# A change to a kernel

A Trainium2 kernel in raw Bass. Each change is traced through the code before it is run; then its result is given, and at the end why.

## The inputs

From the reference program:

~~~python
D_MODEL = 1024
BATCH = 1
SEQ = 512
DEPTH = 1
MIX_WIDTH = D_MODEL
SSM_WIDTH = MIX_WIDTH // 2
ATTN_WIDTH = MIX_WIDTH - SSM_WIDTH
SSM_GROUP = 16
SSM_GROUPS = SSM_WIDTH // SSM_GROUP
SSM_STATE = 64
HEAD_DIM = 64
N_HEADS = ATTN_WIDTH // HEAD_DIM
IDX_HEADS = 8
IDX_DIM = 64
TOPK_MAX = 256
QBLOCK = 32
NUM_BUCKETS = 32
MAX_DISTANCE = 128
EPS = 1e-6
DT_MIN = 1e-3
DT_MAX = 1e-1
SPLITS = (SSM_WIDTH, SSM_WIDTH, ATTN_WIDTH, ATTN_WIDTH, ATTN_WIDTH, ATTN_WIDTH,
          IDX_HEADS * IDX_DIM, IDX_DIM, IDX_HEADS)
IN_WIDTH = 2 * SSM_WIDTH + 4 * ATTN_WIDTH + IDX_HEADS * IDX_DIM + IDX_DIM + IDX_HEADS
POOL_WINDOWS = (2, 4, 8, 16)
N_POOL_GROUPS = len(POOL_WINDOWS)
POOL_GROUP = D_MODEL // 8
POOL_WIDTH = POOL_GROUP * N_POOL_GROUPS
N_HEADS_2 = D_MODEL // HEAD_DIM
N_KV_GROUPS = 2
HEADS_PER_GROUP = N_HEADS_2 // N_KV_GROUPS
ATTN_WIDTH_2 = N_HEADS_2 * HEAD_DIM
N_NSA_BRANCHES = 3
KV_WIDTH = N_NSA_BRANCHES * 2 * N_KV_GROUPS * HEAD_DIM
CMP_BLOCK = 32
def setup_inputs(seed=0):
    out = dict(first_inputs(seed))
    for name, value in second_inputs(seed + 1).items():
        if name != "x":
            out[name + "_2"] = value
    return out
def setup_inputs(seed=0):
    import zlib
    import numpy as np
    out = dict(_drawn_inputs(seed))
    spreads = {}
    factors = {'rel_bias': 4.714,
     'norm_g': 7.694,
     'b_ada': 8.0,
     'q_gain': 8.0,
     'k_gain': 8.0,
     'a_re': 64.0,
     'a_im': 64.0,
     'log_dt': 64.0,
     'b_re': 64.0,
     'b_im': 64.0,
     'c_re': 64.0,
     'c_im': 64.0,
     'w_glu': 3.007,
     'b_glu': 64.0,
     'q_norm_w_2': 38.002,
     'k_norm_w_2': 42.723,
     'cmp_b1_2': 64.0,
     'conv_b_2': 33.856,
     'attn_norm_w_2': 4.286,
     'pool_scale_2': 8.0,
     'cmp_pos_2': 5.92,
     'cmp_w1_2': 3.41,
     'ffn_norm_w_2': 8.0}
    for name, (base, spread) in spreads.items():
        noise = np.random.default_rng([zlib.crc32(name.encode()), seed]).standard_normal(out[name].shape)
        drawn = base * np.exp(spread * noise) if base else spread * noise
        out[name] = __import__('jax').numpy.asarray(drawn.astype(out[name].dtype))
    for name, factor in factors.items():
        out[name] = (out[name] * factor).astype(out[name].dtype)
    return out
~~~

## The kernel

This version passes the check below. Parts that the changes do not touch are left out, as marked.

~~~python
import math
from contextlib import ExitStack
import numpy as np
import concourse.bass as bass
from concourse import mybir
S = 512
D = 1024
KT = D // 128
TT = S // 128
NEG = -1.0e30
TAKEN = -3.0e38
EPS = 1e-6
TOPK = min(256, S // 4)
# ... lines 14 to 19 left out
NCMP = (S - 32) // 16 + 1
DFF = 2752
FT = -(-DFF // 128)
SQ2PI = math.sqrt(2.0 / math.pi)
def program(nc, x, c, rel_bias, norm_g, w_ada, b_ada, w_in, q_gain, k_gain, a_re, a_im, log_dt,
# ... lines 25 to 34 left out
    with ctx:
# ... lines 36 to 38 left out
        arena = ctx.enter_context(nc.sbuf_tensor("arena", [128, ARENA], f32))
# ... lines 40 to 55 left out
        xrow = z.take(4096, TT, D)
        hT = z.take(4096, KT, S)
# ... lines 58 to 64 left out
        colv = z.take(64)
# ... lines 66 to 68 left out
        stat = z.take(192)
# ... lines 70 to 73 left out
        BASE = z.at
# ... lines 75 to 85 left out
        wi = z.take(32, TT, 8)
        score = z.take(2048, TT, S)
        reluq = z.take(1024, 2, S)
        row = z.take(2048, TT, 512)
# ... lines 90 to 152 left out
        oT2 = z.take(4096, 8, S)
        mg = z.take(4096, TT, D)
# ... lines 155 to 164 left out
        mT = hT
        z = Zone(BASE)
        aT = z.take(FT * 512, FT, S)
        fc = z.take(4 * 512, 2, 2, 512)
        ft = z.take(2 * 512, 2, 512)
        xn3 = arena[:, BASE:BASE + 4096].rearrange("p (a b) -> p a b", a=TT)
# ... lines 171 to 174 left out
        def name_proj(*names):
            for n in names:
                b = len(PROJ) % 4
                PROJ[n], PBANK[n], PUSE[n] = len(PROJ), b, uses[b]
                uses[b] += 1
        def name_aux(*names, banks=None):
            for n in names:
                b = 4 + len(AUX) % 4 if banks is None else banks
                AUX[n], ABANK[n], AUSE[n] = len(AUX), b, uses[b]
                uses[b] += 1
        def name_fill(*names, banks=7):
            for n in names:
                FILL[n], FBANK[n], FUSE[n] = len(FILL), banks, uses[banks]
                uses[banks] += 1
        def four(name):
            return [(name, t) for t in range(TT)]
        def ssm_names(q):
            return [("k", q, 0), ("k", q, 1), ("z", q, 0), ("z", q, 1)]
        def rel_names(hp):
            return [("rel", i, h) for i in range(1, TT) for h in (2 * hp, 2 * hp + 1)]
# ... lines 195 to 202 stand in the diff
        before_sub1 = list(uses)
        for n in range(NS1 + 3):
            if 0 <= n - 2 < NS1:
                for e in range(2):
                    name_aux(("pt", n - 2, e), banks=4 + e)
            if 0 <= n - 3 < NS1:
                name_aux(("pv", n - 3), banks=6)
        FILL1_TILES = [("gate", 0), ("gate", 1)] + four("glu")
# ... lines 211 to 235 left out
        for n in range(NS2 + 3):
            if 0 <= n - 2 < NS2:
                for e in range(2):
                    name_aux(("pt2", n - 2, e), banks=4 + e)
            if 0 <= n - 3 < NS2 and (n - 3) % 2:
                name_aux(("pv2", (n - 3) // 2), banks=6)
        FILL_TILES = four("yp1") + four("m10") + four("m11")
# ... lines 243 to 245 left out
        FILL_TO = [round(sum(per_sub[:n + 1])) for n in range(NS2)]
        assert FILL_TO[-1] == len(FILL_MM)
        def fill_ends(n):
# ... lines 249 to 261 stand in the diff
            return bank[PBANK[name]]
        def abank(name):
            return bank[ABANK[name]]
        def fbank(name):
            return bank[FBANK[name]]
        def proj_ready(eng, name):
            eng.wait_ge(proj_done, PROJ[name] + 1)
        def aux_ready(eng, name):
            eng.wait_ge(aux_done, AUX[name] + 1)
# ... lines 271 to 274 left out
        def aux_out(eng, name):
            eng.wait_ge(bank_free[ABANK[name]], AUSE[name] + 1)
# ... lines 277 to 280 left out
        def afree(name):
            return bank_free[ABANK[name]]
# ... lines 283 to 295 left out
        for name, c0 in (("k", 1536), ("v", 2048), ("q", 1024), ("z", 512), ("az", 2560)):
# ... lines 297 to 304 left out
        def wchunk(name, last, w, kt, c0, n=512):
# ... lines 306 to 316 left out
        for name, c0 in (("m10", OFF_MG + 1024), ("m11", OFF_MG + 1536)):
# ... lines 318 to 320 left out
        wchunk("ya1", ("ya1", 3), w_attn_br_2, KT, 512)
        wchunk("wo0", ("wo0", 3), w_o_2, KT, 0)
        wchunk("wo1", ("wo1", 3), w_o_2, KT, 512)
        for J in range(FT // 2):
            n = 256 if J < FT // 2 - 1 else 192
            chunk(("f", J), ("proj", ("fv", 2 * J + 1)), KT, 512,
                  [(0, n, lambda J=J, n=n: cols_of(w_up_2, 0, KT, 256 * J, 256 * J + n)),
# ... lines 328 to 334 stand in the diff
                    parts = [("down", a, None)]
                chunk(("d", a, b), last, 8 if b < 2 else 6, 512, parts)
        slot_full = [sem("slot0_full"), sem("slot1_full")]
        CH, count = {}, [0, 0]
        for n, (name, last, kt, cols, parts) in enumerate(CHUNKS):
            if name == "u":
                CH[name] = (0, 0, kt, cols)
                continue
            count[n % 2] += 16 * (2 if parts[0][0] == "down" else len(parts))
            CH[name] = (n % 2, count[n % 2], kt, cols)
        def weights(eng, name):
            s, full, kt, n = CH[name]
# ... lines 347 to 359 left out
        tables_done = sem("tables_done")
# ... lines 361 to 373 left out
        vec_step = sem("vec_step")
# ... lines 375 to 380 left out
        root_done = sem("root_done")
        xn_done = sem("xn_done")
# ... lines 383 to 449 left out
        mg_done = sem("mg_done")
        x2_done = sem("x2_done")
# ... lines 452 to 454 left out
        act_done = sem("act_done")
# ... lines 456 to 474 left out
        CV_C, CV_G, CV_ADA, CV_G2, CV_GF, CV_SKIP, CV_BGLU, CV_PS, CV_B1 = 0, 8, 16, 32, 40, 48, 52, 56, 60
        CV_GQ, CV_GK = 62, 63
        @block.sync
        def _(sp_):
# ... lines 479 to 488 left out
            for t in range(TT):
                sp_.dma_start(xrow[:, t, :], x[0, 128 * t:128 * t + 128, :]).then_inc(x_in[t], 16)
# ... lines 491 to 513 left out
            def ssm_swap(q):
                aux_out(sp_, ("v", q))
                for r, o in ((0, 64), (64, 0)):
                    sp_.dma_start(Vs[r:r + 64, :, :], Vb[o:o + 64, :, :]).then_inc(v_swapped, 16)
                sp_.wait_ge(scan_done, q + 1)
                w1 = g1[:, 0:512].rearrange("p (a b) -> p a b", a=QG)
                for r, o in ((0, 64), (64, 0)):
                    sp_.dma_start(Vs[r:r + 64, :, :], w1[o:o + 64, :, :]).then_inc(w_swapped, 16)
# ... lines 522 to 530 left out
            for n, (name, last, kt, cols, parts) in enumerate(CHUNKS):
# ... lines 532 to 543 left out
                if name == "v":
                    ssm_spread(0)
                    ssm_swap(0)
                if name == "q":
                    ssm_swap(1)
                    ssm_spread(1)
                    ssm_back(0)
                if name == "z":
                    ssm_back(1)
                    ssm_spread(2)
                    ssm_swap(2)
# ... lines 555 to 562 stand in the diff
                    sp_.dma_start(w3, cols_of(w_in_2, 0, KT, OFF_KV, OFF_KV + 512)).then_inc(kv1_in, 16)
                if n >= 2:
                    kind, res = CHUNKS[n - 2][1]
                    if kind == "used":
                        sp_.wait_ge(chunk_used, res)
                    elif kind == "aux":
                        sp_.wait_ge(aux_done, AUX[res] + 1)
                    elif kind == "fill":
                        fill_ready(sp_, res)
                    else:
                        sp_.wait_ge(proj_done, PROJ[res] + 1)
# ... lines 574 to 584 left out
            for n in range(8):
                a, t = n // 4, n % 4
                sp_.wait_ge(x3_done, n + 1)
                sp_.dma_start(out[0, 128 * t:128 * t + 128, 512 * a:512 * a + 512],
                              xrow[:, t, 512 * a:512 * a + 512]).then_inc(out_done, 16)
            sp_.wait_ge(out_done, 128)
        @block.tensor
        def _(pe):
            seen = [0, 0]
            def begin_aux(name):
# ... lines 595 to 599 left out
            def begin_proj(name):
                assert PROJ[name] == seen[1], (name, PROJ[name], seen)
                seen[1] += 1
                if PUSE[name]:
                    pe.wait_ge(bank_free[PBANK[name]], PUSE[name])
                return bank[PBANK[name]]
            def one_rows(name, t, chunk_name, act, n=512):
                w = weights(pe, chunk_name)
                kt = w.shape[1]
                ps = begin_proj((name, t))
                for k in range(kt):
                    mm = pe.matmul(ps[:, 0:n], act[:, k, 128 * t:128 * t + 128], w[:, k, 0:n],
                                   start=(k == 0), stop=(k == kt - 1))
                mm.then_inc(proj_done, 1)
            def one_cols(name, j, chunk_name, act):
                w = weights(pe, chunk_name)
                kt = w.shape[1]
# ... lines 617 to 620 left out
                mm.then_inc(proj_done, 1)
            def proj_rows(name, chunk_name, act, n=512):
                for t in range(TT):
                    one_rows(name, t, chunk_name, act, n)
# ... lines 625 to 627 left out
            def turn(name, blocks, eye=None):
                ps = begin_aux(name)
                at = 0
                for b in blocks:
                    p, f = b.shape[0], int(np.prod(b.shape[1:]))
                    mm = pe.transpose(ps[0:f, at:at + p], b, ident[0:p, 0:p] if eye is None else eye)
                    at += p
                mm.then_inc(aux_done, 1)
# ... lines 636 to 642 left out
            def x_turns(key, src, ready):
                pe.wait_ge(*ready)
                for k in range(KT):
                    turn((key, k), [src[:, t, 128 * k:128 * k + 128] for t in range(TT)])
# ... lines 647 to 672 left out
            for a in range(2):
# ... lines 674 to 676 left out
                mm.then_inc(aux_done, 1)
# ... lines 678 to 680 left out
            for name, c0, n in (("rb", 0, 512), ("rb2", 512, 128)):
                pe.matmul(begin_aux(name)[0:8, 0:n], rb_in[0:33, :], onehot[0:33, c0:c0 + n],
                          start=True, stop=True).then_inc(aux_done, 1)
# ... lines 684 to 692 left out
            def ssm_taps(q):
# ... lines 694 to 696 left out
                for a in range(2):
# ... lines 698 to 702 left out
                    mm.then_inc(aux_done, 1)
# ... lines 704 to 707 left out
            def ssm_kernels(q):
                ssm_taps(q)
                ssm_inputs(q)
            def ssm_chunks(q):
                pe.wait_ge(U_in, 16 * L)
                aux_out(pe, ("z", q, 0))
                aux_out(pe, ("z", q, 1))
                ps = begin_aux(("v", q))
                for g in range(QG):
                    mm = pe.matmul(ps[:, NCH * g:NCH * g + NCH], Wn[:, g, :], U[:, QG * q + g, :],
                                   start=True, stop=True)
                mm.then_inc(aux_done, 1)
            def ssm_out(q):
                pe.wait_ge(t_in, 16 * L * (q + 1))
                pe.wait_ge(s_done, q + 1)
                ps = begin_aux(("y", q))
                for g in range(QG):
                    pe.matmul(ps[:, NCH * g:NCH * g + NCH], Tm[:, g, :], U[:, QG * q + g, :],
                              start=True, stop=False)
                    mm = pe.matmul(ps[:, NCH * g + 1:NCH * g + NCH],
                                   CLs[q % 2][:, g, 1:L + 1, :].rearrange("p a b -> p (a b)"), Vb[:, g, 0:NCH - 1],
                                   start=False, stop=True)
                mm.then_inc(aux_done, 1)
            def rels(hp):
                for i in range(1, TT):
                    n = 128 * (i + 1)
                    for h in (2 * hp, 2 * hp + 1):
                        r = 64 * (h % 2)
                        pe.matmul(begin_aux(("rel", i, h))[:, 0:n], qiT[r:r + 64, hp, 128 * i:128 * i + 128],
                                  kiT[r:r + 64, 0:n], start=True, stop=True).then_inc(aux_done, 1)
# ... lines 738 to 741 left out
            mm.then_inc(proj_done, 1)
# ... lines 743 to 745 left out
            turn("wi", [wiT[:, 128 * t:128 * t + 128] for t in range(TT)], ident[64:72, 64:72])
            one_cols("qi", 1, "qi", hT)
            ssm_chunks(0)
# ... lines 749 to 751 left out
            one_cols("qi", 2, "qi", hT)
            proj_out(pe, ("qi", 1))
            rels(1)
# ... lines 755 to 766 stand in the diff
            one_rows("v", 0, "v", hT)
            ssm_out(1)
            one_rows("v", 1, "v", hT)
            ssm_kernels(2)
            one_rows("v", 2, "v", hT)
            ssm_chunks(2)
            pe.wait_ge(knorm_done, TT)
            for m in range(4):
                turn(("kt", m), [row[:, t, 128 * m:128 * m + 128] for t in range(TT)])
            one_rows("v", 3, "v", hT)
# ... lines 777 to 786 stand in the diff
            for m in range(4):
                turn(("qt", m), [row[:, t, 128 * m:128 * m + 128] for t in range(TT)])
            ssm_out(3)
# ... lines 790 to 792 left out
            def pair_scores(n):
                i, p = SUB1[n]
                for e in range(2):
                    r = slice(64 * e, 64 * e + 64)
# ... lines 797 to 805 left out
            def pair_values(n):
# ... lines 807 to 815 left out
                mm.then_inc(aux_done, 1)
            def pair_fill(n):
                for key, k in FILL1_MM[2 * n:2 * n + 2]:
# ... lines 819 to 827 left out
                    s_, _, kt, cols = CH[key if kind == "gate" else "glu"]
# ... lines 829 to 849 left out
            def row_turn(key, src, t, ready):
                pe.wait_ge(*ready)
                for a in range(2):
                    turn((key, t, a), [src[:, t, 128 * k:128 * k + 128] for k in range(4 * a, 4 * a + 4)])
            for t in range(TT):
                for j in range(2):
# ... lines 856 to 861 left out
                    mm.then_inc(proj_done, 1)
# ... lines 863 to 944 left out
            for i in range(TT + 1):
                if i < TT:
                    for odd in range(2):
# ... lines 948 to 953 left out
                        mm.then_inc(aux_done, 1)
# ... lines 955 to 973 left out
            def sub_values(n):
# ... lines 975 to 991 left out
                else:
                    assert AUX[key] == seen[0], (key, seen)
                    seen[0] += 1
                    mm.then_inc(aux_done, 1)
            def sub_fill(n):
                for m in range(FILL_TO[n - 1] if n else 0, FILL_TO[n]):
# ... lines 998 to 1002 left out
                    s_, _, kt, cols = CH[key[0]]
# ... lines 1004 to 1010 left out
            for i in range(TT):
                aux_out(pe, ("cp", i))
            for n in range(NS2 + 3):
# ... lines 1014 to 1017 left out
                    sub_turn(n - 2)
                if 0 <= n - 3 < NS2:
# ... lines 1020 to 1059 stand in the diff
        def _(act):
            step = Steps(act, act_step)
            for a, src in ((0, a_re), (1, a_im)):
# ... lines 1063 to 1067 left out
            act.activation(silc[:, 8:16], abank("ccol")[:, 0:8], ACT.Tanh, scale=0.5).then_inc(act_tanhc, 1)
            aux_ready(act, "lam")
            act.activation(sp[:, 2:4, :], abank("lam")[:, 0:64].rearrange("p (a b) -> p a b", a=2), ACT.Copy)\
               .then_inc(afree("lam"), 1)
            for t in range(TT):
# ... lines 1073 to 1075 left out
                act.activation(sqx, xrow[:, t, :], ACT.Square, accum_out=stat[:, t:t + 1]).then_inc(sq_done, 1)
            for t in range(TT):
                act.wait_ge(root_done, t + 1)
                act.activation(xrow[:, t, :], xrow[:, t, :], ACT.Copy, scale=stat[:, t:t + 1]).then_inc(xn_done, 1)
# ... lines 1080 to 1083 left out
            for k in range(KT):
                aux_ready(act, ("x", k))
                act.activation(hT[:, k, :], abank(("x", k))[:, :], ACT.Copy).then_inc(afree(("x", k)), 1)
            for k in range(0, KT, 2):
                aux_out(act, ("x", k))
            for name, dst, top_scale in (("c1", X1, 1.0), ("c2", X2, -1.0)):
# ... lines 1090 to 1092 left out
                ins.then_inc(afree(name), 1)
            for a, dst in enumerate((bre, bim)):
                aux_ready(act, f"bt{a}")
                act.activation(dst, abank(f"bt{a}")[:, :].rearrange("p (i g) -> p g i", g=G), ACT.Copy)\
                   .then_inc(afree(f"bt{a}"), 1)
            for name, c0, n in (("rb", 0, 512), ("rb2", 512, 128)):
                aux_ready(act, name)
                act.activation(rb_row[0:8, c0:c0 + n], abank(name)[0:8, 0:n], ACT.Copy).then_inc(afree(name), 1)
# ... lines 1101 to 1114 left out
            def ssm_taps(q):
                for a in range(2):
# ... lines 1117 to 1121 left out
                    act.activation(Kx[0:GC, 4 * a:4 * a + 4, 112:240],
                                   abank(("k", q, a))[0:GC, :].rearrange("p (a b) -> p a b", a=4),
                                   ACT.Copy).then_inc(afree(("k", q, a)), 1)
            def ssm_inputs(q):
                for a in range(2):
                    aux_ready(act, ("z", q, a))
                    act.activation(Wn[:, 4 * a:4 * a + 4, :],
                                   abank(("z", q, a))[:, :].rearrange("p (a b) -> p a b", a=4),
                                   ACT.Copy).then_inc(afree(("z", q, a)), 1)
            def ssm_kernels(q):
                ssm_taps(q)
                ssm_inputs(q)
            def ssm_chunks(q):
                aux_ready(act, ("v", q))
                if q:
                    act.wait_ge(aux_done, AUX[("y", q - 1)] + 1)
                act.activation(Vb, abank(("v", q))[:, :].rearrange("p (a b) -> p a b", a=QG),
                               ACT.Copy).then_inc(afree(("v", q)), 1)
            def ssm_out(q):
                aux_ready(act, ("y", q))
                if q:
                    act.wait_ge(y_saved, 16 * L * q)
                act.activation(Yq[q], abank(("y", q))[:, :].rearrange("p (a b) -> p a b", a=QG),
                               ACT.Copy).then_inc(afree(("y", q)), 1)
            for j in range(4):
                proj_ready(act, ("u", j))
                act.activation(u[:, j, :].rearrange("p (s c) -> p s c", s=L),
                               pbank(("u", j))[:, :].rearrange("p (c s) -> p s c", s=L),
                               ACT.Copy).then_inc(pfree(("u", j)), 1)
            def qi_in(j):
                proj_ready(act, ("qi", j))
                act.activation(qiT[:, j, :], pbank(("qi", j))[:, :], ACT.Copy).then_inc(pfree(("qi", j)), 1)
# ... lines 1154 to 1156 left out
            act.activation(wiT, pbank("ki")[64:72, :], ACT.Copy).then_inc(pfree("ki"), 1)
            def rows_in_(name, dst, ts=range(TT)):
                for t in ts:
                    proj_ready(act, (name, t))
                    act.activation(dst[:, t, :], pbank((name, t))[:, :], ACT.Copy)\
                       .then_inc(pfree((name, t)), 1)
            def columns_in(name, dst, gain=1.0):
                for m in range(4):
                    aux_ready(act, (name, m))
                    act.activation(dst[:, m, :], abank((name, m))[:, :], ACT.Copy, scale=gain)\
                       .then_inc(afree((name, m)), 1)
            def az_in(t):
                proj_ready(act, ("az", t))
                act.activation(az[:, t, :], pbank(("az", t))[:, :], ACT.Tanh, scale=0.5).then_inc(az_tanh, 1)
            def z_in(j):
                proj_ready(act, ("z", j))
                act.activation(sz[:, j, :].rearrange("p (s c) -> p s c", s=L),
                               pbank(("z", j))[:, :].rearrange("p (c s) -> p s c", s=L),
                               ACT.Tanh, scale=0.5).then_inc(sz_tanh, 1)
            def rels(hp):
                for i in range(1, TT):
                    n = 128 * (i + 1)
                    for h in (2 * hp, 2 * hp + 1):
# ... lines 1180 to 1183 left out
                        act.activation(reluq[:, m % 2, 0:n], abank(("rel", i, h))[:, 0:n], ACT.Relu)\
                           .then_inc(afree(("rel", i, h)), 1)
            def gelu_tanh(j):
                act.wait_ge(y_skip, j + 1)
                act.activation(gt[:, j % 2, :], gt[:, j % 2, :], ACT.Tanh, scale=SQ2PI * 0.044715).then_inc(y_tanh, 1)
            qi_in(0)
            ssm_kernels(0)
            aux_ready(act, "wi")
            act.activation(wi, abank("wi")[:, 0:32].rearrange("p (a b) -> p a b", a=TT), ACT.Copy,
                           scale=8 ** -0.5).then_inc(afree("wi"), 1)
            qi_in(1)
            ssm_chunks(0)
            rels(0)
            qi_in(2)
# ... lines 1198 to 1208 stand in the diff
            ssm_out(1)
            rows_in_("v", v1, (1,))
            ssm_kernels(2)
            rows_in_("v", v1, (2,))
            ssm_chunks(2)
            act.wait_ge(gbias_done, 1)
            columns_in("kt", kT, colv[:, CV_GK:CV_GK + 1])
# ... lines 1216 to 1228 stand in the diff
            z_in(1)
            act.wait_ge(y_saved, 16 * L * 3)
            columns_in("qt", qT, colv[:, CV_GQ:CV_GQ + 1])
            ssm_out(3)
# ... lines 1233 to 1249 left out
            def pair_turned(n):
# ... lines 1251 to 1253 left out
                for e in range(2):
                    aux_ready(act, ("pt", n, e))
                    act.activation(pT[:, n % 2, e, 0:128 * (i + 1)], abank(("pt", n, e))[:, 0:128 * (i + 1)],
                                   ACT.Copy).then_inc(afree(("pt", n, e)), 1)
            for n in range(NS1 + 2):
# ... lines 1259 to 1262 left out
                if n < NS1:
                    for kind, j in fill1_ends(n):
                        if kind == "glu":
                            fill_ready(act, ("glu", j))
                            if j >= 2:
# ... lines 1268 to 1278 stand in the diff
                    act.activation(dst[:, m, :], abank((key, m))[:, :], ACT.Copy).then_inc(afree((key, m)), 1)
            act.wait_ge(x1_done, 2 * TT)
            act.dma_start(posr[0:32, :], cmp_pos_2[0].rearrange("a (k p) d -> (a k) (p d)", p=2)).then_inc(small_in, 16)
# ... lines 1282 to 1284 left out
            for t in range(TT):
                proj_ready(act, ("kv1", t))
                act.activation(kvr[:, t, 0:384], pbank(("kv1", t))[:, 0:384], ACT.Copy)
                act.activation(vs2[:, 0, t, :], pbank(("kv1", t))[:, 384:512], ACT.Copy)\
# ... lines 1289 to 1297 left out
            def up_in(j):
                proj_ready(act, ("up", j))
                act.activation(upT[:, j, :], pbank(("up", j))[:, :], ACT.Copy).then_inc(pfree(("up", j)), 1)
# ... lines 1301 to 1304 left out
            act.activation(kcT[:, :, 2, 0:32:2], abank("pos")[:, 0:32].rearrange("p (a b) -> p a b", a=2), ACT.Copy)\
               .then_inc(afree("pos"), 1)
            many_columns_in("ks", ksT, range(4))
            for n in range(4):
                aux_ready(act, ("kc", n))
                act.activation(kcT[0:64, n // 2, n % 2, :], abank(("kc", n))[0:64, :], ACT.Copy)
                act.activation(kcT[64:128, n // 2, n % 2, 0:S - 1], abank(("kc", n))[64:128, 1:S], ACT.Copy)\
                   .then_inc(afree(("kc", n)), 1)
# ... lines 1313 to 1326 left out
            act.activation(kcmp[:, :, 0:NCMP], abank("kcm")[:, 0:64].rearrange("p (a b) -> p a b", a=2)[:, :, 0:NCMP],
                           ACT.Copy).then_inc(afree("kcm"), 1)
            tanh_rows("m00", mg, 0, (2, 3))
            for j in range(4):
                proj_ready(act, ("ypm", j))
                act.activation(ypT[:, j, :], pbank(("ypm", j))[:, :], ACT.Copy,
                               scale=colv[:, CV_PS + j:CV_PS + j + 1]).then_inc(pfree(("ypm", j)), 1)
            for i in range(TT + 1):
# ... lines 1335 to 1339 left out
                if i >= 1:
                    aux_ready(act, ("cp", i - 1))
                    act.activation(pTc[:, i - 1, :], abank(("cp", i - 1))[:, :], ACT.Copy)\
                       .then_inc(afree(("cp", i - 1)), 1)
# ... lines 1344 to 1351 left out
            def sub_turned(n):
# ... lines 1353 to 1357 left out
                for e in range(2):
                    aux_ready(act, ("pt2", n, e))
                    act.activation(pT2[:, n % 2, e, 0:128 * (i + 1)], abank(("pt2", n, e))[:, 0:128 * (i + 1)],
                                   ACT.Copy).then_inc(afree(("pt2", n, e)), 1)
            for n in range(NS2 + 2):
# ... lines 1363 to 1366 left out
                if n < NS2:
                    for key, t in fill_ends(n):
                        if key != "yp1":
# ... lines 1370 to 1377 stand in the diff
                    proj_ready(act, (key, j))
                    if a == 0 and j == 0:
                        act.wait_ge(cvw_done, 2)
                    if a == 0 and j >= 2:
                        act.wait_ge(act_done, j - 1)
                    act.activation(fc[0:m, j % 2, a, :], pbank((key, j))[0:m, :], ACT.Identity,
                                   scale=cvw[0:m, a, 2, j:j + 1], bias=cvw[0:m, a, 3, j:j + 1]).then_inc(tap_done, 1)
                act.wait_ge(gatec_done, j + 1)
                act.activation(ft[0:m, j % 2, :], fc[0:m, j % 2, 0, :], ACT.Tanh, scale=0.5).then_inc(ftanh_done, 1)
        @block.gpsimd
        def _(pool):
# ... lines 1389 to 1397 left out
            def root(cols):
# ... lines 1399 to 1401 left out
                pool.tensor_tensor(stat[:, cols], stat[:, cols], halves[:, 0:n], ALU.pow).then_inc(root_done, 1)
# ... lines 1403 to 1405 left out
            for t in range(TT):
                pool.wait_ge(sq_done, t + 1)
                step(pool.tensor_scalar(stat[:, t:t + 1], stat[:, t:t + 1], 1.0 / D, EPS, ALU.mult, ALU.add))
                pool.tensor_tensor(stat[:, t:t + 1], stat[:, t:t + 1], halves[:, 0:1], ALU.pow).then_inc(root_done, 1)
# ... lines 1410 to 1417 left out
            for q in range(NQ):
# ... lines 1419 to 1435 left out
                pool.sem_inc(cl_done, 1)
# ... lines 1437 to 1446 left out
                pool.sem_inc(zt_done, 1)
                if q == 0:
                    pool.wait_ge(tables_done, 1)
# ... lines 1450 to 1482 left out
            for n, (i, p) in enumerate(SUB1):
                cols = 128 * (i + 1)
# ... lines 1485 to 1507 left out
            def pool_mix():
                for j in range(4):
                    proj_out(pool, ("up", j))
                for j, w in enumerate((2, 4, 8, 16)):
                    src, m, flip = upT[:, j, :], 1, 0
                    while m < w:
                        dst = (plT[:, j, :], tmp2[:, 0:512])[flip] if w in (2, 8) else (tmp2[:, 0:512], plT[:, j, :])[flip]
# ... lines 1515 to 1559 left out
        def _(v):
# ... lines 1561 to 1563 left out
            v.sem_inc(afree("ccol"), 1)
            v.tensor_scalar(silc[:, 0:8], silc[:, 0:8], 0.5, None, ALU.mult).then_inc(silc_done, 1)
            aux_ready(v, "cols")
            step(v.tensor_copy(colv[:, 8:32], abank("cols")[:, 8:32]))
            v.sem_inc(afree("cols"), 1)
            roots = [TT]
            def root(cols, scale):
                n = cols.stop - cols.start
                m_, y_, w_ = stat[:, cols], stat[:, 96:96 + n], stat[:, 128:128 + n]
                step(v.tensor_scalar(m_, m_, scale, EPS, ALU.mult, ALU.add))
# ... lines 1574 to 1577 left out
                    step(v.scalar_tensor_tensor(m_ if it == 2 else y_, w_, 1.5, y_, ALU.add, ALU.mult))
            def row_square(t, scratch):
                step(v.tensor_tensor_reduce(scratch, xrow[:, t, :], xrow[:, t, :], 1.0, 0.0, ALU.mult, ALU.add,
# ... lines 1581 to 1590 stand in the diff
                return sp[:, n, :]
            def mul(o, a, b):
                step(v.tensor_tensor(o, a, b, ALU.mult))
# ... lines 1594 to 1605 left out
            def mod_cols(s):
# ... lines 1607 to 1610 left out
                v.sem_inc(afree(("mod", s)), 1)
            def h_odd(a):
                m_ = modc[:, 8 + 4 * a:12 + 4 * a]
                step(v.scalar_tensor_tensor(m_, m_, 1.0, colv[:, CV_G + 4 * a:CV_G + 4 * a + 4], ALU.add, ALU.mult))
                v.sem_inc(mod_done, 1)
# ... lines 1616 to 1714 left out
            def flat(a, rows=slice(0, 128)):
                return a[rows, :, :].rearrange("p a b -> p (a b)")
            aux_out(v, "c1")
            aux_out(v, "c2")
            v.sem_inc(prep_done, 1)
            v.tensor_copy(t_(E8C), t_(COS))
            step(v.tensor_copy(t_(E8S), t_(SIN)))
            step(v.tensor_copy(t_(R8), t_(ER)))
# ... lines 1723 to 1728 stand in the diff
            step(v.tensor_copy(near[:, 1, 0, :], t_(E8S)))
            tabs = reluq.rearrange("p a b -> p (a b)")
# ... lines 1731 to 1734 left out
            step(ins)
            for n, hi in ((1, 2), (2, 3), (4, 4)):
                times(far, n + 1, n, 1, hi, tabs)
# ... lines 1738 to 1746 stand in the diff
            def scan(q):
                v.wait_ge(rot_done, q + 1)
                v.tensor_tensor_scan(g1[:, 0:512], flat(r8), flat(Vb), 0.0, ALU.mult, ALU.add).then_inc(scan_done, 1)
            def scores(hp):
                for i in range(1, TT):
                    n = 128 * (i + 1)
                    for h in (2 * hp, 2 * hp + 1):
                        m = 6 * hp + 2 * (i - 1) + h % 2
                        aux_out(v, ("rel", i, h))
# ... lines 1756 to 1762 left out
            def topk(i, rounds, end=False):
                s = score[:, i, 0:128 * (i + 1)]
                for _ in range(rounds):
                    step(v.max(sml[:, 8:16], s))
                    step(v.match_replace(s, sml[:, 8:16], s, TAKEN))
                if end:
                    v.tensor_scalar(s, s, TAKEN, NEG, ALU.not_equal, ALU.mult).then_inc(topk_done, 1)
            def head_norm(name, gain, done, buf, heads=8, sq=score[:, 0, :]):
# ... lines 1771 to 1777 left out
                for t in range(TT):
# ... lines 1779 to 1784 left out
                    ins.then_inc(done, 1)
# ... lines 1786 to 1809 left out
            aux_out(v, "wi")
# ... lines 1811 to 1814 left out
            scores(3)
            v.wait_ge(rel_used, 24)
# ... lines 1817 to 1829 stand in the diff
            scan(3)
            z_in(0)
# ... lines 1832 to 1858 left out
            v.wait_ge(aux_done, AUX[("y", 3)] + 1)
            v.tensor_copy(silb, silc[:, 0:8].unsqueeze(2).broadcast_to((128, KT, 128))).then_inc(silb_done, 1)
            def pair_logits(n):
                i, p = SUB1[n]
                cols = 128 * (i + 1)
# ... lines 1864 to 1875 left out
            def pair_normed(n):
                i, p = SUB1[n]
                cols, c0, c1 = 128 * (i + 1), 28 + 2 * (n % 2), 40 + 2 * (n % 4)
# ... lines 1879 to 1883 left out
            def pair_out(n):
                i, p = SUB1[n]
                aux_ready(v, ("pv", n))
                v.scalar_tensor_tensor(oT[:, p, 128 * i:128 * i + 128], abank(("pv", n))[:, 0:128], 0.5,
                                       az[:, p, 128 * i:128 * i + 128], ALU.mult, ALU.mult)\
                    .then_inc(afree(("pv", n)), 1)
# ... lines 1890 to 1900 left out
            def row_scaled_one(dst, t):
                v.wait_ge(root_done, roots[0])
                v.tensor_scalar(dst[:, t, :], xrow[:, t, :], stat[:, t:t + 1], None, ALU.mult).then_inc(xn_done, 1)
            def turned_in(key, t, col):
                for a in range(2):
                    aux_ready(v, (key, t, a))
                    g_ = colv[:, col + 4 * a:col + 4 * a + 4].unsqueeze(2).broadcast_to((128, 4, 128))
                    v.tensor_tensor(hT[:, 4 * a:4 * a + 4, 128 * t:128 * t + 128],
                                    abank((key, t, a))[:, :].rearrange("p (a b) -> p a b", a=4), g_, ALU.mult)\
                        .then_inc(afree((key, t, a)), 1)
# ... lines 1911 to 1992 left out
            def compressed_scores(i):
                if i >= 2:
                    v.wait_ge(aux_done, AUX[("cp", i - 2)] + 1)
                for odd in range(2):
                    aux_ready(v, ("cq", i, odd))
                    dst = pc[:, i % 2, :].rearrange("p (a o b) -> p a o b", a=8, o=2)[:, :, odd, 0:NCMP]
                    ps = abank(("cq", i, odd))[:, 0:256].rearrange("p (a b) -> p a b", a=8)[:, :, 0:NCMP]
                    v.tensor_tensor(dst, ps, cmpmask[:, i:i + 1, 0:NCMP].broadcast_to((128, 8, NCMP)), ALU.add)\
                        .then_inc(afree(("cq", i, odd)), 1)
# ... lines 2002 to 2025 left out
            def sub_logits(n):
                i, p, b = SUB2[n]
                cols = 128 * (i + 1)
# ... lines 2029 to 2036 left out
            def sub_normed(n):
                i, p, b = SUB2[n]
                cols, c0, c1 = 128 * (i + 1), 28 + 2 * (n % 2), 40 + 2 * (n % 4)
# ... lines 2040 to 2046 left out
            def sub_out(u):
                i, p, b = SUB2[2 * u]
                aux_ready(v, ("pv2", u))
                v.tensor_copy(oT2[:, p, 128 * i:128 * i + 128], abank(("pv2", u))[:, 0:128])\
                    .then_inc(afree(("pv2", u)), 1)
# ... lines 2052 to 2065 left out
            for j in range(2):
                for t in range(TT):
# ... lines 2068 to 2070 left out
                    v.scalar_tensor_tensor(buf[:, t, :], buf[:, t, :], 1.0, pbank((f"ya{j}", t))[:, :], ALU.add, ALU.mult)\
                        .then_inc(pfree((f"ya{j}", t)), 1)
                    proj_out(v, (f"ya{j}", t))
# ... lines 2074 to 2091 stand in the diff
                    v.wait_ge(tap_done, 2 * j + a + 1)
                    f_, ps = fc[0:m, j % 2, a, :], pbank((key, j))
                    step(v.scalar_tensor_tensor(f_[:, 1:S], ps[0:m, 0:S - 1], cvw[0:m, a, 1, j:j + 1], f_[:, 1:S],
# ... lines 2095 to 2097 left out
                    v.sem_inc(pfree((key, j)), 1)
                    if a == 0:
                        v.sem_inc(gatec_done, 1)
# ... lines 2101 to 2103 left out
                v.tensor_tensor(aT[0:m, j, :], ft[0:m, j % 2, :], fc[0:m, j % 2, 1, :], ALU.mult).then_inc(act_done, 1)
            n_added = [0]
# ... lines 2106 to 2153 left out
~~~

## The check

Each version is built for the chip and then run in the instruction-level simulator with its race detector on. The run must end, and the outputs must be finite and agree with the reference within bounds. A version can fail by a data race, a semaphore race, a deadlock, NaN or inf, wrong values, a read of memory that it has not written, or a refusal by the build. The simulator fills memory that was never written with NaN and refuses most reads of bytes that still belong to an earlier tile.

## Change 1, to the kernel above

~~~diff
--- before.py
+++ after.py
@@ -195,8 +195,8 @@
         name_aux("ccol", "lam", "cols", *[("x", k) for k in range(KT)], "c1", "c2", "bt0", "bt1",
                  "rb", "rb2", ("mod", 0), ("mod", 1), ("mod", 2), ("mod", 3), "cols2")
         name_proj(*four("u"), "ki", *four("qi"), *four("k"), *four("v"), *four("q"), *four("z"), *four("az"))
-        name_aux(*ssm_names(0), "wi", ("v", 0), *rel_names(0), *rel_names(1), *rel_names(2), *rel_names(3),
-                 *ssm_names(1), ("y", 0), ("v", 1), ("y", 1), *ssm_names(2), ("v", 2), *four("kt"), ("y", 2),
+        name_aux(*ssm_names(0), "wi", ("v", 0), *rel_names(0), *rel_names(1), *rel_names(2), ("y", 0), *ssm_names(1),
+                 *rel_names(3), ("v", 1), ("y", 1), *ssm_names(2), ("v", 2), *four("kt"), ("y", 2),
                  *ssm_names(3), ("v", 3), *four("qt"), ("y", 3))
         SUB1 = [(i, p) for i in range(TT) for p in range(4)]
         NS1 = len(SUB1)
@@ -249,13 +249,14 @@
             return [FILL_MM[m][0] for m in range(FILL_TO[n - 1] if n else 0, FILL_TO[n])
                     if m + 1 == len(FILL_MM) or FILL_MM[m + 1][0] != FILL_MM[m][0]]
         name_proj(*four("ya0"), *four("ya1"))
-        name_aux(*[("mt", m) for m in range(8)])
-        name_proj(*[(f"wo{j}", t) for t in range(TT) for j in range(2)])
-        name_aux(*[("h3", k) for k in range(KT)])
+        name_aux(*[("mt", t, a) for t in range(TT) for a in range(2)])
+        WO = [("wo0", 0), ("wo0", 1), ("wo1", 0), ("wo1", 1), ("wo0", 2), ("wo1", 2), ("wo0", 3), ("wo1", 3)]
+        name_proj(*WO)
+        name_aux(*[("h3", t, a) for t in range(TT) for a in range(2)])
         for j in range(FT):
             name_proj(("fg", j), ("fv", j))
-        for a in range(2):
-            name_proj(*four(f"dn{a}"))
+        name_aux(*four("dn0"))
+        name_proj(*four("dn1"))
         proj_done, aux_done, fill_done = sem("proj_done"), sem("aux_done"), sem("fill_done")
         bank_free = [sem(f"bank_free{b}") for b in range(8)]
         def pbank(name):
@@ -328,7 +329,7 @@
                    (256, 256 + n, lambda J=J, n=n: cols_of(w_up_2, 0, KT, DFF + 256 * J, DFF + 256 * J + n))])
         for a in range(2):
             for b in range(3):
-                last = ("used", 1 + 2 * a + b) if b < 2 else ("proj", (f"dn{a}", 3))
+                last = ("used", 1 + 2 * a + b) if b < 2 else (("aux", "proj")[a], (f"dn{a}", 3))
                 if b < 2:
                     parts = [(0, 512, lambda a=a, b=b: cols_of(w_down_2, 8 * b, 8 * b + 8, 512 * a, 512 * a + 512))]
                 else:
@@ -555,8 +556,8 @@
                 if name == "az":
                     ssm_back(2)
                     ssm_spread(3)
+                    ssm_swap(3)
                 if name == ("gate", 0):
-                    ssm_swap(3)
                     ssm_back(3)
                 if name == "kv2":
                     aux_ready(sp_, ("pv", NS1 - 1))
@@ -755,12 +756,12 @@
             one_cols("qi", 3, "qi", hT)
             proj_out(pe, ("qi", 2))
             rels(2)
+            ssm_out(0)
             one_rows("k", 0, "k", hT)
+            ssm_kernels(1)
             proj_out(pe, ("qi", 3))
             rels(3)
-            ssm_kernels(1)
             one_rows("k", 1, "k", hT)
-            ssm_out(0)
             ssm_chunks(1)
             one_rows("k", 2, "k", hT)
             one_rows("k", 3, "k", hT)
@@ -777,10 +778,10 @@
             one_rows("q", 0, "q", hT)
             ssm_out(2)
             one_rows("q", 1, "q", hT)
+            ssm_kernels(3)
             one_rows("q", 2, "q", hT)
-            ssm_kernels(3)
+            ssm_chunks(3)
             one_rows("q", 3, "q", hT)
-            ssm_chunks(3)
             one_cols("z", 0, "z", hT)
             one_cols("z", 1, "z", hT)
             pe.wait_ge(qnorm_done, TT)
@@ -1020,40 +1021,71 @@
                     sub_values(n - 3)
             aux_out(pe, ("pv2", NS2 // 2 - 1))
             pe.wait_ge(lg2_done, 2 * NS2)
+            def merge_turn(t):
+                pe.wait_ge(mg_done, TT + t + 1)
+                for a in range(2):
+                    turn(("mt", t, a), [mg[:, t, 128 * m:128 * m + 128] for m in range(4 * a, 4 * a + 4)])
+            def wo(j, t):
+                for a in range(2):
+                    aux_out(pe, ("mt", t, a))
+                one_rows(f"wo{j}", t, f"wo{j}", mT)
             proj_rows("ya0", "ya0", oT2)
-            proj_rows("ya1", "ya1", oT2)
-            pe.wait_ge(mg_done, 2 * TT)
-            for m in range(8):
-                turn(("mt", m), [mg[:, t, 128 * m:128 * m + 128] for t in range(TT)])
-            for m in range(8):
-                aux_out(pe, ("mt", m))
-            for t in range(TT):
-                for j in range(2):
-                    one_rows(f"wo{j}", t, f"wo{j}", mT)
-            x_turns("h3", xn3, (xn_done, 3 * TT))
-            for k in range(KT):
-                aux_out(pe, ("h3", k))
-            for j in range(FT):
+            one_rows("ya1", 0, "ya1", oT2)
+            one_rows("ya1", 1, "ya1", oT2)
+            merge_turn(0)
+            one_rows("ya1", 2, "ya1", oT2)
+            merge_turn(1)
+            one_rows("ya1", 3, "ya1", oT2)
+            merge_turn(2)
+            wo(0, 0)
+            merge_turn(3)
+            wo(0, 1)
+            wo(1, 0)
+            wo(1, 1)
+            wo(0, 2)
+            row_turn("h3", xn3, 0, (xn_done, 2 * TT + 1))
+            wo(1, 2)
+            row_turn("h3", xn3, 1, (xn_done, 2 * TT + 2))
+            wo(0, 3)
+            row_turn("h3", xn3, 2, (xn_done, 2 * TT + 3))
+            wo(1, 3)
+            def up_part(a, key, j, cols):
+                m = 128 if j < FT - 1 else 64
                 w = weights(pe, ("f", j // 2))
-                m = 128 if j < FT - 1 else 64
+                c0 = 256 * a + 128 * (j % 2)
+                ps = pbank((key, j))
+                for k in range(KT):
+                    mm = pe.matmul(ps[0:m, cols], w[:, k, c0:c0 + m], hT[:, k, cols], start=(k == 0), stop=(k == KT - 1))
+                return mm
+            for t in range(3):
+                for a in range(2):
+                    aux_out(pe, ("h3", t, a))
+            for a, key in enumerate(("fg", "fv")):
+                begin_proj((key, 0))
+                up_part(a, key, 0, slice(0, 384))
+                if a == 0:
+                    row_turn("h3", xn3, 3, (xn_done, 2 * TT + 4))
+            for a in range(2):
+                aux_out(pe, ("h3", 3, a))
+            for a, key in enumerate(("fg", "fv")):
+                up_part(a, key, 0, slice(384, 512)).then_inc(proj_done, 1)
+            for j in range(1, FT):
                 for a, key in enumerate(("fg", "fv")):
-                    c0 = 256 * a + 128 * (j % 2)
-                    ps = begin_proj((key, j))
-                    for k in range(KT):
-                        mm = pe.matmul(ps[0:m, :], w[:, k, c0:c0 + m], hT[:, k, :], start=(k == 0), stop=(k == KT - 1))
-                    mm.then_inc(proj_done, 1)
-            pe.wait_ge(act_done, FT)
+                    begin_proj((key, j))
+                    up_part(a, key, j, slice(0, 512)).then_inc(proj_done, 1)
             for a in range(2):
-                banks = [begin_proj((f"dn{a}", t)) for t in range(TT)]
+                banks = [(begin_aux, begin_proj)[a]((f"dn{a}", t)) for t in range(TT)]
                 for b in range(3):
                     w = weights(pe, ("d", a, b))
+                    if a == 0:
+                        pe.wait_ge(act_done, min(8 * b + 8, FT))
                     for t in range(TT):
                         for k in range(8 * b, min(8 * b + 8, FT)):
                             m = 128 if k < FT - 1 else 64
                             mm = pe.matmul(banks[t][:, :], aT[0:m, k, 128 * t:128 * t + 128], w[0:m, k - 8 * b, :],
                                            start=(k == 0), stop=(k == FT - 1))
                         if b == 2:
-                            mm.then_inc(proj_done, 1)
+                            mm.then_inc((aux_done, proj_done)[a], 1)
                     if b < 2:
                         mm.then_inc(chunk_used, 1)
         @block.scalar
@@ -1198,11 +1230,11 @@
             rels(1)
             qi_in(3)
             rels(2)
+            ssm_out(0)
             rows_in_("k", row, (0,))
+            ssm_kernels(1)
             rels(3)
-            ssm_kernels(1)
             rows_in_("k", row, (1,))
-            ssm_out(0)
             ssm_chunks(1)
             rows_in_("k", row, (2, 3))
             rows_in_("v", v1, (0,))
@@ -1216,13 +1248,14 @@
             rows_in_("v", v1, (3,))
             rows_in_("q", row, (0,))
             ssm_out(2)
-            rows_in_("q", row, (1, 2))
+            rows_in_("q", row, (1,))
             ssm_kernels(3)
             act.wait_ge(r8_done, NQ)
             act.wait_ge(rb_spread, 16)
             act.dma_start(biasT, bass.AP(rb_dram.tensor, 127, [[639, 128], [81920, 8], [1, 512]])).then_inc(bias_in, 16)
+            rows_in_("q", row, (2,))
+            ssm_chunks(3)
             rows_in_("q", row, (3,))
-            ssm_chunks(3)
             gelu_tanh(0)
             gelu_tanh(1)
             z_in(0)
@@ -1268,11 +1301,6 @@
                                 act.wait_ge(ys_done, j - 1)
                             act.activation(gt[:, j % 2, :], fbank(("glu", j))[:, :], ACT.Tanh, scale=0.25,
                                            bias=colv[:, CV_BGLU + j:CV_BGLU + j + 1]).then_inc(ffree(("glu", j)), 1)
-            def scaled_columns_in(key, n, col):
-                for k in range(n):
-                    aux_ready(act, (key, k))
-                    act.activation(hT[:, k, :], abank((key, k))[:, :], ACT.Copy,
-                                   scale=colv[:, col + k:col + k + 1]).then_inc(afree((key, k)), 1)
             def many_columns_in(key, dst, ms, src=None):
                 for m in ms:
                     aux_ready(act, (key, m))
@@ -1370,8 +1398,12 @@
                             fill_ready(act, (key, t))
                             act.activation({"m10": row2, "m11": plT}[key][:, t, :], fbank((key, t))[:, :], ACT.Tanh,
                                            scale=0.5).then_inc(ffree((key, t)), 1)
-            many_columns_in("mt", mT, range(8))
-            scaled_columns_in("h3", KT, CV_GF)
+            for t in range(TT):
+                for a in range(2):
+                    aux_ready(act, ("mt", t, a))
+                    act.activation(mT[:, 4 * a:4 * a + 4, 128 * t:128 * t + 128],
+                                   abank(("mt", t, a))[:, :].rearrange("p (a b) -> p a b", a=4), ACT.Copy)\
+                       .then_inc(afree(("mt", t, a)), 1)
             for j in range(FT):
                 m = 128 if j < FT - 1 else 64
                 for a, key in enumerate(("fg", "fv")):
@@ -1581,10 +1613,6 @@
                                             stat[:, t:t + 1]))
                 v.tensor_scalar(stat[:, t:t + 1], stat[:, t:t + 1], 1.0 / D, EPS, ALU.mult, ALU.add).then_inc(ms_done, 1)
                 roots[0] += 1
-            def row_scaled(dst):
-                for t in range(TT):
-                    v.wait_ge(root_done, roots[0] - TT + t + 1)
-                    v.tensor_scalar(dst[:, t, :], xrow[:, t, :], stat[:, t:t + 1], None, ALU.mult).then_inc(xn_done, 1)
             LDT, DT, LR, LI, XR, TH, ER, COS, SIN = 0, 1, 2, 3, 4, 5, 6, 7, 8
             E8C, E8S, R8, SG = 10, 11, 12, 13
             def t_(n):
@@ -1723,6 +1751,9 @@
             for n in range(3):
                 cmul(t_(E8C), t_(E8S), t_(E8C), t_(E8S), t_(E8C), t_(E8S), t_(20), t_(21), t_(22), t_(23))
                 mul(t_(R8), t_(R8), t_(R8))
+            aux_ready(v, "cols2")
+            step(v.tensor_copy(colv[:, 32:64], abank("cols2")[:, 0:32]))
+            v.sem_inc(afree("cols2"), 1)
             v.memset(far[:, 0, 0, :], 1.0)
             v.memset(far[:, 1, 0, :], 0.0)
             v.tensor_copy(near[:, 0, 0, :], t_(E8C))
@@ -1738,9 +1769,6 @@
             for tab in (near, far):
                 step(v.tensor_scalar(tab[64:128, 1, :, :], tab[64:128, 1, :, :], -1.0, None, ALU.mult))
             v.sem_inc(tables_done, 1)
-            aux_ready(v, "cols2")
-            step(v.tensor_copy(colv[:, 32:64], abank("cols2")[:, 0:32]))
-            v.sem_inc(afree("cols2"), 1)
             v.tensor_scalar(colv[:, CV_BGLU:CV_BGLU + 4], colv[:, CV_BGLU:CV_BGLU + 4], 0.5, None, ALU.mult)
             v.tensor_scalar(colv[:, CV_GQ:CV_GQ + 1], colv[:, CV_GQ:CV_GQ + 1], 0.125, None, ALU.mult)\
                 .then_inc(gbias_done, 1)
@@ -1817,13 +1845,14 @@
             for i in range(1, TT):
                 d = score[:, i, 128 * i:128 * i + 128]
                 step(v.tensor_tensor(d, d, tri, ALU.add))
-            topk(1, TOPK // 8, True)
+            topk(1, 8)
             scan(1)
+            topk(1, TOPK // 8 - 8, True)
             topk(2, TOPK // 8, True)
             head_norm("k", None, knorm_done, row)
-            topk(3, TOPK // 8 - 5)
+            topk(3, 4)
             scan(2)
-            topk(3, 5, True)
+            topk(3, TOPK // 8 - 4, True)
             gelu_in(0)
             gelu_in(1)
             head_norm("q", None, qnorm_done, row)
@@ -2074,18 +2103,36 @@
                     d = mg[:, t, 512 * j:512 * j + 512]
                     v.tensor_tensor(d, d, buf[:, t, :], ALU.add).then_inc(mg_done, 1)
             def half_added(name, t, j, done):
+                d = xrow[:, t, 512 * j:512 * j + 512]
+                n_added[0] += 1
+                if (name, j) == ("dn", 0):
+                    aux_ready(v, ("dn0", t))
+                    v.scalar_tensor_tensor(d, abank(("dn0", t))[:, :], 0.5, d, ALU.mult, ALU.add).then_inc(done, 1)
+                    return
                 proj_ready(v, (f"{name}{j}", t))
-                d = xrow[:, t, 512 * j:512 * j + 512]
                 v.scalar_tensor_tensor(d, pbank((f"{name}{j}", t))[:, :], 0.5, d, ALU.mult, ALU.add).then_inc(done, 1)
-                n_added[0] += 1
                 v.wait_ge(done, n_added[0])
                 v.sem_inc(pfree((f"{name}{j}", t)), 1)
+            def x2_square(t):
+                half_added("wo", t, 1, x2_done)
+                row_square(t, aT[:, 8:10, :].rearrange("p a b -> p (a b)"))
             n_added = [0]
-            for t in range(TT):
-                for j in range(2):
-                    half_added("wo", t, j, x2_done)
-                row_square(t, aT[:, 8:10, :].rearrange("p a b -> p (a b)"))
-            row_scaled(xn3)
+            half_added("wo", 0, 0, x2_done)
+            half_added("wo", 1, 0, x2_done)
+            x2_square(0)
+            x2_square(1)
+            row_scaled_one(xn3, 0)
+            row_scaled_one(xn3, 1)
+            half_added("wo", 2, 0, x2_done)
+            turned_in("h3", 0, CV_GF)
+            x2_square(2)
+            turned_in("h3", 1, CV_GF)
+            row_scaled_one(xn3, 2)
+            half_added("wo", 3, 0, x2_done)
+            turned_in("h3", 2, CV_GF)
+            x2_square(3)
+            row_scaled_one(xn3, 3)
+            turned_in("h3", 3, CV_GF)
             for j in range(FT):
                 m = 128 if j < FT - 1 else 64
                 for a, key in enumerate(("fg", "fv")):
~~~

### Trace

1. Hunks in order.
 - Names: `("y", 0)` and `ssm_names(1)` move ahead of `rel_names(3)`, so aux banks shift.
 - Tail names: `mt` and `h3` become (t, a), `wo` follows `WO`, and `dn0` moves to aux banks.
 - Chunk `("d", 0, 2)` ends on an aux name.
 - SP: `ssm_swap(3)` moves from `gate` to `az`.
 - PE: `ssm_out(0)`, `ssm_kernels(1)`, `ssm_kernels(3)` and `ssm_chunks(3)` move. The tail becomes `merge_turn`, `wo` and `up_part`, with staged `act_done` waits.
 - ACT: matching moves, `scaled_columns_in` removed, and `mt` evacuated by row.
 - DVE: `row_scaled` removed, `cols2` read earlier, `topk` split, and the `wo`/`h3` tail interleaved.

2. Does the aux order match PE issue? PE runs `rels(2)`, `ssm_out(0)`, `ssm_kernels(1)`, `rels(3)`, `ssm_chunks(1)`, `ssm_out(1)`. The names give rel 2, y0, ssm 1, rel 3, v1, y1. Later come `ssm_out(2)`, `ssm_kernels(3)`, `ssm_chunks(3)`, qt, `ssm_out(3)`, against y2, ssm 3, v3, qt, y3. They are equal. ACT evacuates in that same order, so each bank's frees arrive in use order.

3. Can `ssm_out(0)` wait for ever before `k`? It needs `t_in` and `s_done`. SP runs `ssm_spread(0)` and `ssm_swap(0)` at `name == "v"`, ahead of that chunk's reuse wait. Reaching it needs at most the chunks before `k`, whose last use is no later than `("qi", 3)`, already issued. The swap waits for scan 0. No printed line shows `scan(0)`. `scores(3)` is followed directly by `v.wait_ge(rel_used, 24)`, the masks, the topk and `scan(1)`, so scan 0 must precede `scores(3)`. It therefore does not need `rels(3)`, and no cycle shows. The pool's order for `s_done` is left out. Vb must hold state 0 before y0, and ACT writes v1 there only after `AUX[("y", q - 1)] + 1`.

4. Buffers of the early y0: ACT writes `Yq[0]` before `rels(3)`. The placement of Yq is left out, so an alias with qiT or kiT cannot be tested. Wn for q=1 is written after `("z", 1, a)`, which PE issues after v0; the Trainium skill's TensorE page says matmuls complete in program order, so v0 has read Wn.

5. Does `ssm_swap(3)` at `az` block SP in a cycle? It waits for v3 out, then `scan_done` 4. DVE reaches scan 3 after `gelu_in(0)`, `gelu_in(1)` and the q norm. Those need y0 and y1 (`ssm_back` at `q` and `z`, earlier on SP) and q rows, whose chunk is already loaded. PE issues v3 after q2, and ACT takes it before q3. Nothing visible there needs the az chunk. Vs is safe: v3 enters Vb only after y2, which waited for `s_done` 3.

6. Topk: TOPK is 128, so 16 rounds. Split as 8 + 8 for row 1 and 4 + 12 for row 3, both total 16. `scan` writes g1 and topk touches score and sml, so nothing mixes.

7. `cols2`: the copy is under `step`, before the later scaling of `colv` and before `gbias_done`. Its aux name precedes `ssm_names(0)`. Reading it earlier also frees the bank earlier. The printed lines between the old and new places contain no other evacuation.

8. `merge_turn(t)` waits `mg_done` at 4 + t + 1. DVE loops j then t with one increment each, so row 0 of half 1 is the fifth: correct. The four transposes fill 512 columns and ACT writes `mT[:, 4 * a:4 * a + 4, 128 * t:...]`, the right layout. Before `wo(0, 0)`, mt 0 is out. mt 2 reuses the banks of mt 0 after ACT frees them.

9. `WO` against the calls: (wo0,0), (wo0,1), (wo1,0), (wo1,1), (wo0,2), (wo1,2), (wo0,3), (wo1,3); PE calls `wo(0,0)`, `wo(0,1)`, `wo(1,0)`, `wo(1,1)`, `wo(0,2)`, `wo(1,2)`, `wo(0,3)`, `wo(1,3)`. `begin_proj` asserts hold, and DVE consumes in the same sequence. Its fifth `wo` reuses the first's bank, freed by `half_added("wo", 0, 0, ...)`.

10. The h3 handshake. DVE scales rows 0 and 1 after wo1 rows 0 and 1, giving `xn_done` 2·TT + 2. PE turns row 0 after `wo(0, 2)` and row 1 after `wo(1, 2)`. DVE then does `turned_in` 0, square 2, `turned_in` 1, scale 2, `turned_in` 2 (after `wo(0, 3)`), square 3 and scale 3. Row 2's turn needs row 0's banks, already freed. Each wait points to something issued earlier. `row_scaled_one` waits for `roots[0]`, which counts both squares already sent. The pool's tail loop is left out; the old `row_scaled` waited one root per row, which suggests per-row increments but does not prove that the pool starts before row 3.

11. hT is also mT. Does `turned_in("h3", t)` overwrite rows that wo still reads? Row 0's turn follows `wo(1, 0)`; row 2's follows `wo(1, 2)`; row 3's follows `wo(1, 3)`. DVE waits for the turn and PE completes in order, so the reads are over. The ACT write of mT is ordered through `aux_out` on PE.

12. xn3 and the square scratch lie over older buffers from BASE. The first scratch write follows `wo(1, 0)`, issued after `merge_turn(3)`. All mg turns and ya reads are therefore complete. aT row 0 overwrites xn3 only after fg0/fv0, which come after the last h3 turn.

13. `up_part` in two column parts: fg0 writes 0:384 for all k, then 384:512 with a new `start`. The Trainium skill's PSUM page says the flag clears bits over the whole bank, not data, so the finished 384 columns stay and no later matmul adds to them. Rows 0 to 2 of h3 are waited out first, then row 3. Columns read and written meanwhile are disjoint. `proj_done` rises for fg0, then fv0, in name order. For j = 21, m is 64 as before.

14. dn0 takes four successive aux names, hence four distinct banks 4 to 7, freed by `turned_in`. At b = 0, 1, 2 PE waits `act_done` 8, 16, 22, covering aT blocks 0–7, 8–15, 16–21. dn1 starts after the 22 wait. SP waits `aux_done` for `("dn0", 3)`; PE increments `aux_done` for a = 0. In `half_added` the dn0 branch increments `done` and counts `n_added`, which is reset before the down part, so `x3_done` still reaches 8. Its bank is never used again, so a missing free harms nothing.

15. Removed helpers: `mt` and `h3` have replacements in both engines. `turned_in` with `CV_GF` multiplies by columns 40 + 4a, the same gains as before. No printed line still calls the removed functions.

16. No fault found in what is printed. The riskiest access is the DVE write of h3 into hT while wo matmuls run, closed by `row_turn("h3", xn3, 0, ...)` standing after `wo(1, 0)`, and likewise for later rows. The open points are `Yq[0]` and the pool's root loop. The forecast is that the version passes.

Verdict before the run: it passes the check (chance of passing: 82 in 100).

### Result

The version failed with a data race.

~~~text
RaceCondition: Single-core race (core 0)
WRITE(arena) without proper synchronization with prior op READ(arena) which is DVE instruction #206, but this WRITE is only synchronized with DVE instructions through #177.
Prior Instruction I-6718 : DVE TensorTensor wait:S[vec_step]>=141 out=[dt.float32@arena_set+21536:[[53200, 128], [1, 32]]] in=[dt.float32@arena_set+29184:[[53200, 128], [1, 32]], dt.float32@arena_set+29312:[[53200, 128], [1, 32]]] op=AluOpType.subtract 
Current Instruction I-4657 : ACT Activation wait:S[aux_done]>=29 out=[dt.float32@arena_set+29184:[[53200, 128], [1, 256]]] in=[dt.float32@bank4_set:[[512, 128], [1, 256]], 0, 1, 0] func=ActivationFunctionType.Relu  update:S[bank_free4]++1
~~~

## Trying a fix

The message names an ACT Relu writing 256 columns of `arena` at +29184 after `aux_done` 29, and DVE #206, a subtract that reads 32 columns there. Counting aux names, number 28 is `("rel", 1, 0)`, so the write is the first one into `reluq`. DVE builds its tables with `tabs`, a view of `reluq`, as scratch. Before the change, the free of `cols2` stood after the tables; `("z", 0, 1)`, four names later on the same bank, waited for it, so PE, and ACT through `aux_done`, came after the tables. The change moved that free before them, right behind the `cols2` copy, likely DVE #177, so the order went with it. A repair can order ACT after the tables; `tables_done` already marks that point, and waiting there keeps the early `cols2` free.

~~~diff
--- before.py
+++ after.py
@@ -1221,4 +1221,5 @@
             qi_in(0)
             ssm_kernels(0)
+            act.wait_ge(tables_done, 1)
             aux_ready(act, "wi")
             act.activation(wi, abank("wi")[:, 0:32].rearrange("p (a b) -> p a b", a=TT), ACT.Copy,
~~~

DVE raises `tables_done` after the last `step` of the tables, so every `reluq` write follows all reads of `tabs`. Standing before `wi`, the wait also covers the `qi_in(1)` and Vb writes that the old free ordered. The printed table code needs nothing that ACT produces later, and the single increment cannot upset a count. Only the `("z", 0, 1)` copy into Wn stays ahead. Faults in the moved y0 or the new tail may have been hidden. Chance of passing: 74 in 100.

The patched version passed the check.

The run confirms that `act.wait_ge(tables_done, 1)` removes the race, with the early `cols2` free kept; the patched version was not run on a chip. The wait in `begin_aux` and the body of `times` are left out; the link through `("z", 0, 1)` is read from the names, from `begin_proj` and from the message's bound at DVE #177. The patch adds more order than the reported race needs: for that race a wait just before `rels(0)` would do, and the lines that place `qiT` and Vb are left out. Given up is overlap of the `wi`, `qi_in(1)` and Vb copies with the tables. "Only the `("z", 0, 1)` copy" holds for ACT alone: no printed wait holds PE's `("z", 0, 1)` products or its `wi` turn behind the tables either.

## Why change 1 failed

A buffer lent as scratch needs an order between its last scratch read and the next engine's write. Here no wait stated one: a bank free, given for another purpose, protected the lines only through its place in DVE's program order. On a chip the Relu could spoil the far table (not run): the Trainium skill's overview calls unsynchronized access by independent engines to the same memory a real hazard.

The trace in hindsight. Step 7 went wrong. It said of the `cols2` move that "Reading it earlier also frees the bank earlier" and treated that as harmless. It checked the order of the copy against the later scaling of `colv`, but not what the late `v.sem_inc(afree("cols2"), 1)` had been holding back.

The printed code showed it: between the new and old positions of the free stands `tabs = reluq.rearrange(...)` and its use in `times`. None of ACT's printed gates before the first Relu names `tables_done`. The Pool's `pool.wait_ge(tables_done, 1)` comes after `pool.sem_inc(zt_done, 1)`, so it gives ACT no printed order for the first `rels(0)`.

Step 16 therefore ranked the wrong access riskiest, its "No fault found in what is printed" missed a fault that the printed lines show, and its forecast of a pass was false. No step of the trace looked at the use of `reluq` as scratch.

To carry over. When a change moves a semaphore increment, such as a bank free, earlier on its engine, list the buffers that the instructions now behind it still touch, and check whether a wait for that increment was the only thing ordering another engine's conflicting access to them.
